# A change to a kernel

A Trainium2 kernel in Tile. Each change is traced through the code before it is run; then its result is given, and at the end why.

## The reference

~~~python
import math
import jax, jax.numpy as jnp
from jax import lax
import numpy as np
D_MODEL = 1024
BATCH = 1
SEQ = 512
DEPTH = 1
HEAD_DIM = 64
SWA_HEADS = 8
SWA_KV_HEADS = 2
SWA_GROUP = SWA_HEADS // SWA_KV_HEADS
WINDOW = 128
DIFF_HEADS = 4
DIFF_VDIM = 2 * HEAD_DIM
BLOCK = 128
D_FF = 2816
CONV_WIDTH = 3
RMS_EPS = 1e-6
NEG_INF = -1e30
SWA_Q = SWA_HEADS * HEAD_DIM
SWA_KV = SWA_KV_HEADS * HEAD_DIM
DIFF_QK = DIFF_HEADS * 2 * HEAD_DIM
DIFF_V = DIFF_HEADS * DIFF_VDIM
IN_COLS = SWA_Q + 2 * SWA_KV + 2 * DIFF_QK + DIFF_V + 2 * D_MODEL
kernel_name = "hybrid_swa_sink_diffattn_alibi_convffn_adaln"
def _rmsnorm(x, g):
    xf = x.astype(jnp.float32)
    y = xf * lax.rsqrt(jnp.mean(xf * xf, axis=-1, keepdims=True) + RMS_EPS)
    return (y * g.astype(jnp.float32)).astype(x.dtype)
def _alibi_slopes(n):
    return jnp.array([2.0 ** (-8.0 * (i + 1) / n) for i in range(n)], dtype=jnp.float32)
def _sliding_window_attention(q, k, v, sinks, slopes):
    b, s, _, d = q.shape
    nb = s // BLOCK
    qb = q.reshape(b, nb, BLOCK, SWA_KV_HEADS, SWA_GROUP, d)
    def with_prev(t):
        tb = t.reshape(b, nb, BLOCK, SWA_KV_HEADS, d)
        prev = jnp.concatenate([jnp.zeros_like(tb[:, :1]), tb[:, :-1]], axis=1)
        return jnp.concatenate([prev, tb], axis=2)
    kb, vb = with_prev(k), with_prev(v)
    scores = jnp.einsum('bnqkgd,bnskd->bnkgqs', qb, kb).astype(jnp.float32) * (d ** -0.5)
    qi = jnp.arange(BLOCK)[:, None]
    kj = jnp.arange(2 * BLOCK)[None, :]
    delta = qi + BLOCK - kj
    key_pos = jnp.arange(nb)[:, None, None] * BLOCK - BLOCK + kj[None]
    valid = (delta >= 0) & (delta < WINDOW) & (key_pos >= 0)
    bias = -slopes[:, :, None, None] * delta.astype(jnp.float32)
    scores = jnp.where(valid[None, :, None, None], scores + bias, NEG_INF)
    sink = jnp.broadcast_to(sinks.astype(jnp.float32).reshape(SWA_KV_HEADS, SWA_GROUP, 1, 1),
                            scores.shape[:-1] + (1,))
    probs = jax.nn.softmax(jnp.concatenate([scores, sink], axis=-1), axis=-1)[..., :-1]
    out = jnp.einsum('bnkgqs,bnskd->bnqkgd', probs.astype(v.dtype), vb)
    return out.reshape(b, s, SWA_HEADS * d)
def _diff_attention(q, k, v, lam, lam_init, subln_g, slopes):
    b, s = q.shape[:2]
    nb = s // BLOCK
    qb = jnp.moveaxis(q.reshape(b, nb, BLOCK, DIFF_HEADS, 2, HEAD_DIM), 1, 0)
    key_pos = jnp.arange(s)
    scale = HEAD_DIM ** -0.5
    def block_fn(args):
        qblk, n = args
        scores = jnp.einsum('bqhmd,bshmd->bhmqs', qblk, k).astype(jnp.float32) * scale
        q_pos = n * BLOCK + jnp.arange(BLOCK)
        delta = q_pos[:, None] - key_pos[None, :]
        scores = scores - slopes[:, None, None, None] * delta.astype(jnp.float32)
        scores = jnp.where(delta >= 0, scores, NEG_INF)
        p = jax.nn.softmax(scores, axis=-1)
        a = p[:, :, 0] - lam * p[:, :, 1]
        return jnp.einsum('bhqs,bshe->bqhe', a.astype(v.dtype), v)
    out = lax.map(block_fn, (qb, jnp.arange(nb)))
    out = jnp.moveaxis(out, 0, 1).reshape(b, s, DIFF_HEADS, DIFF_VDIM)
    out = _rmsnorm(out, subln_g) * (1.0 - lam_init)
    return out.reshape(b, s, DIFF_V)
def _conv_ffn(h, w_up, conv_w, conv_b, w_down):
    u = h @ w_up
    a, g = jnp.split(u, 2, axis=-1)
    s = a.shape[1]
    ap = jnp.pad(a, ((0, 0), (CONV_WIDTH - 1, 0), (0, 0)))
    a = ap[:, 0:s] * conv_w[0] + ap[:, 1:s + 1] * conv_w[1] + ap[:, 2:s + 2] * conv_w[2] + conv_b
    return (jax.nn.gelu(a, approximate=False) * g) @ w_down
def setup_inputs(seed: int = 0) -> dict:
    key = jax.random.key(seed)
    ks = jax.random.split(key, 20)
    nrm = lambda k, shape, s: jax.random.normal(k, shape, jnp.float32) * s
    D = D_MODEL
    return {
        "x": nrm(ks[0], (BATCH, SEQ, D), 1.0),
        "c": nrm(ks[1], (BATCH, D), 1.0),
        "w_ada": nrm(ks[2], (DEPTH, D, 6 * D), 0.5 * D ** -0.5),
        "b_ada": nrm(ks[3], (DEPTH, 6 * D), 0.02),
        "norm1_g": 1.0 + nrm(ks[4], (DEPTH, D), 0.02),
        "w_in": nrm(ks[5], (DEPTH, D, IN_COLS), D ** -0.5),
        "swa_sinks": nrm(ks[6], (DEPTH, SWA_HEADS), 1.0),
        "diff_lambda": nrm(ks[7], (DEPTH, 4, HEAD_DIM), 0.1),
        "diff_subln_g": 1.0 + nrm(ks[8], (DEPTH, DIFF_VDIM), 0.02),
        "w_branch_swa": nrm(ks[9], (DEPTH, SWA_Q, D), SWA_Q ** -0.5),
        "w_branch_diff": nrm(ks[10], (DEPTH, DIFF_V, D), DIFF_V ** -0.5),
        "w_out": nrm(ks[11], (DEPTH, D, D), D ** -0.5),
        "norm2_g": 1.0 + nrm(ks[12], (DEPTH, D), 0.02),
        "w_up": nrm(ks[13], (DEPTH, D, 2 * D_FF), D ** -0.5),
        "conv_w": nrm(ks[14], (DEPTH, CONV_WIDTH, D_FF), CONV_WIDTH ** -0.5),
        "conv_b": nrm(ks[15], (DEPTH, D_FF), 0.02),
        "w_down": nrm(ks[16], (DEPTH, D_FF, D), D_FF ** -0.5),
        "final_g": 1.0 + nrm(ks[17], (D,), 0.02),
    }
def reference(x, c, w_ada, b_ada, norm1_g, w_in, swa_sinks, diff_lambda, diff_subln_g,
              w_branch_swa, w_branch_diff, w_out, norm2_g, w_up, conv_w, conv_b, w_down, final_g):
    b, s, _ = x.shape
    sizes = [SWA_Q, SWA_KV, SWA_KV, DIFF_QK, DIFF_QK, DIFF_V, D_MODEL, D_MODEL]
    points = [int(p) for p in np.cumsum(sizes)[:-1]]
    slopes_swa = _alibi_slopes(SWA_HEADS).reshape(SWA_KV_HEADS, SWA_GROUP)
    slopes_diff = _alibi_slopes(DIFF_HEADS)
    cs = jax.nn.silu(c)
    for l in range(DEPTH):
        mod = cs @ w_ada[l] + b_ada[l]
        shift1, scale1, gate1, shift2, scale2, gate2 = [m[:, None, :] for m in jnp.split(mod, 6, axis=-1)]
        h = _rmsnorm(x, norm1_g[l]) * (1.0 + scale1) + shift1
        proj = h @ w_in[l]
        qa, ka, va, qd, kd, vd, ga, gd = jnp.split(proj, points, axis=-1)
        out_a = _sliding_window_attention(
            qa.reshape(b, s, SWA_HEADS, HEAD_DIM),
            ka.reshape(b, s, SWA_KV_HEADS, HEAD_DIM),
            va.reshape(b, s, SWA_KV_HEADS, HEAD_DIM),
            swa_sinks[l], slopes_swa)
        lam_init = 0.8 - 0.6 * math.exp(-0.3 * l)
        lp = diff_lambda[l].astype(jnp.float32)
        lam = jnp.exp(jnp.sum(lp[0] * lp[1])) - jnp.exp(jnp.sum(lp[2] * lp[3])) + lam_init
        out_d = _diff_attention(
            qd.reshape(b, s, DIFF_HEADS, 2, HEAD_DIM),
            kd.reshape(b, s, DIFF_HEADS, 2, HEAD_DIM),
            vd.reshape(b, s, DIFF_HEADS, DIFF_VDIM),
            lam, lam_init, diff_subln_g[l], slopes_diff)
        merged = (jax.nn.sigmoid(ga) * (out_a @ w_branch_swa[l])
                  + jax.nn.sigmoid(gd) * (out_d @ w_branch_diff[l]))
        x = x + gate1 * (merged @ w_out[l])
        h2 = _rmsnorm(x, norm2_g[l]) * (1.0 + scale2) + shift2
        x = x + gate2 * _conv_ffn(h2, w_up[l], conv_w[l], conv_b[l], w_down[l])
    return _rmsnorm(x, final_g)
_drawn_inputs = setup_inputs
def setup_inputs(seed=0):
    import zlib
    import numpy as np
    out = dict(_drawn_inputs(seed))
    spreads = {}
    factors = {'norm1_g': 8.0,
     'swa_sinks': 100.505,
     'diff_lambda': 3.973,
     'diff_subln_g': 27.309,
     'norm2_g': 8.0,
     'conv_b': 22.233,
     'final_g': 24.826}
    for name, (base, spread) in spreads.items():
        noise = np.random.default_rng([zlib.crc32(name.encode()), seed]).standard_normal(out[name].shape)
        drawn = base * np.exp(spread * noise) if base else spread * noise
        out[name] = __import__('jax').numpy.asarray(drawn.astype(out[name].dtype))
    for name, factor in factors.items():
        out[name] = (out[name] * factor).astype(out[name].dtype)
    return out
~~~

## The kernel

This version passes the check below. Parts that the changes do not touch are left out, as marked.

~~~python
from contextlib import ExitStack
import concourse.bass as bass
import concourse.tile as tile
from concourse import mybir
from concourse.masks import make_identity
from concourse._compat import with_exitstack
F32 = mybir.dt.float32
F32R = mybir.dt.float32r
AF = mybir.ActivationFunctionType
ALU = mybir.AluOpType
PSUM = bass.MemoryType.PSUM
P = 128
D = 1024
S = 512
KT = D // P
NT = S // P
DFF = 2816
FT = DFF // P
EPS = 1e-6
NEG = -1e30
LAM_INIT = 0.2
SWA_PAIRS = 4
DIFF_HEADS = 4
# ... lines 24 to 35 stand in the diff
@with_exitstack
def kernel_body(
    ctx: ExitStack,
    tc: tile.TileContext,
# ... lines 40 to 45 stand in the diff
    swa_sinks: bass.AP,
    diff_lambda: bass.AP,
    w_branch_swa: bass.AP,
    w_branch_diff: bass.AP,
    w_out: bass.AP,
    w_up: bass.AP,
    w_down: bass.AP,
    final_g: bass.AP,
    out: bass.AP,
):
# ... lines 56 to 58 left out
    def pool(name, bufs=1, space=None, stack=ctx):
        kw = {} if space is None else {"space": space}
        return stack.enter_context(tc.tile_pool(name=name, bufs=bufs, reuse_waits="tile", **kw))
    cpool = pool("const")
# ... lines 63 to 65 left out
    def bank(tag, bufs, shape, name, dt=F32):
# ... lines 67 to 71 left out
    def tbank(name, shape=(P, S)):
        return bank("t", 2, list(shape), name)
# ... lines 74 to 82 left out
    def split(hi, lo, src):
        nc.scalar.copy(hi, src)
        nc.vector.tensor_sub(lo, src, hi.bitcast(F32))
# ... lines 86 to 92 left out
                nc.tensor.matmul(o, lhs[a], rhs[b], start=start, stop=stop)
    ident = cpool.tile([P, P], F32, name="ident")
    make_identity(nc, ident)
    ones = cpool.tile([P, P], F32, name="ones")
    nc.gpsimd.memset(ones, 1.0)
    warm = cpool.tile([P, 1], F32, name="warm")
    nc.vector.memset(warm, 0.0)
# ... lines 100 to 107 stand in the diff
    blate, n1g, n2g = cols[:, 24:56], cols[:, 56:64], cols[:, 64:72]
    cv, sublnc = cols[:, 72:160], cols[:, 160:161]
    sink = cpool.tile([P, 8], F32, name="sink")
    lamv = cpool.tile([P, 4, 64], F32, name="lamv")
    def rstd_start(ssq, n, d, wpool, plus=None):
        ms = wpool.tile([P, n], F32, tag="rs_a", bufs=3, name="ms")
        if plus is None:
            nc.vector.tensor_scalar(ms, ssq, 1.0 / d, EPS, ALU.mult, ALU.add)
        else:
            nc.vector.scalar_tensor_tensor(ms, ssq, 1.0 / d, plus, ALU.mult, ALU.add)
        r0 = wpool.tile([P, n], F32, tag="rs_c", bufs=3, name="r0")
        nc.gpsimd.tensor_tensor(r0, ms, mhalf[:, :n], ALU.pow)
        return ms, r0
    def rstd_end(dst, ms, r0, n, wpool):
        t = wpool.tile([P, n], F32, tag="rs_b", bufs=3, name="rt")
        if n == 1:
            nc.vector.scalar_tensor_tensor(t, r0, r0, ms, ALU.mult, ALU.mult)
        else:
            nc.vector.tensor_mul(t, r0, r0)
            nc.vector.tensor_mul(t, t, ms)
        nc.vector.scalar_tensor_tensor(dst, t, -3.0, r0, ALU.add, ALU.mult)
    def rstd_m2(dst, ssq, n, d, wpool, plus=None):
        rstd_end(dst, *rstd_start(ssq, n, d, wpool, plus), n, wpool)
# ... lines 131 to 134 left out
    hTh, hTl = parts_of("h"), parts_of("l")
    p1 = ExitStack()
    pp = pool("p1", stack=p1)
    xT = big.tile([P, KT // 2, 2 * S], F32, tag="qa", name="xT")
    adaw, w0, wts = {}, {}, {}
    def load_ada(k):
        if k % 4 < 2:
            adaw[k] = big.tile([P, 2, D], F32, tag=("outh", "outl")[k % 4], name=f"adaw{k}")
# ... lines 143 to 149 stand in the diff
    def x_of(k):
# ... lines 151 to 158 stand in the diff
        load_w0(k)
    nc.sync.dma_start(sink, swa_sinks[0].partition_broadcast(P))
    nc.sync.dma_start(
        lamv.rearrange("p a b -> p (a b)"), diff_lambda[0].rearrange("a b -> (a b)").partition_broadcast(P)
    )
    acc = [sbank("aka"), sbank("aqa0"), sbank("aqa1"), fbank("av0"), fbank("av1"), vbank("ava"), tbank("av2"), tbank("av3")]
    FEATURES = {0: 0, 5: 1, 1: 2, 2: 3}
    TOKENS = {3: 0, 4: 1, 6: 2, 7: 3}
    man = ExitStack()
    man.enter_context(tc.manual_schedule(engines={nc.vector.engine, nc.scalar.engine, nc.tensor.engine, nc.gpsimd.engine}))
# ... lines 169 to 175 stand in the diff
    nc.vector.reciprocal(cs, cs)
    nc.vector.tensor_mul(cs, cs, ccol)
    csb = big.tile([P, D], F32, tag="row", name="csb")
    for hf in range(2):
        for k in range(4):
# ... lines 181 to 243 stand in the diff
        w, h = ((0, 0), (1, 0), (0, 1))[p]
        start, stop = k == 0 and p == 0, k == KT - 1 and p == 2
        ht = (hTh, hTl)[h][k]
        if i in FEATURES:
            c = FEATURES[i] * P
            nc.tensor.matmul(acc[i], wts[k][w][:, c : c + P], ht, start=start, stop=stop)
        else:
            t = TOKENS[i] * P
# ... lines 252 to 258 stand in the diff
                product(k, i, 0)
        elif part == 1:
# ... lines 261 to 268 stand in the diff
    for k in range(KT):
        n = k + 1
        mm_k(k, 0)
        if n < KT:
            split_hi(n)
# ... lines 274 to 281 stand in the diff
            h_low(n)
        mm_k(k, 2)
    qsc = cpool.tile([P, 4], F32, name="qsc")
    for i in range(4):
        nc.gpsimd.memset(qsc[0:64, i : i + 1], 2.0 ** (i - 2))
        nc.gpsimd.memset(qsc[64:128, i : i + 1], 2.0 ** (i + 2))
    dsw = cpool.tile([P, 256], F32, name="dsw")
# ... lines 289 to 291 left out
    ddf = cpool.tile([P, 512], F32, name="ddf")
# ... lines 293 to 298 left out
    at = ExitStack()
# ... lines 300 to 303 left out
    def evac(hi, lo, src, scale=None):
        if scale is None:
            nc.scalar.copy(hi, src)
            nc.vector.tensor_sub(lo, src, hi.bitcast(F32))
        else:
            nc.scalar.activation(hi, src, AF.Copy, scale=scale)
            nc.vector.scalar_tensor_tensor(lo, src, scale, hi.bitcast(F32), ALU.mult, ALU.subtract)
    def evac_q(i):
        evac(qa[:, i, 0], qa[:, i, 1], acc6[i], qsc[:, i : i + 1])
    evac(ka[:, 0], ka[:, 1], acc[0])
    evac(qa[:, 0, 0], qa[:, 0, 1], acc[1], qsc[:, 0:1])
    vv = [big.tile([P, DIFF_HEADS, S], F32R, tag=f"vv{g}", name=f"vv{g}") for g in "hl"]
    vaT = big.tile([P, S], F32, tag="sq2", name="vaT")
    def keep_v(i):
        t = TOKENS[i] * P
        evac(*(v[:, :, t : t + P] for v in vv), acc[i].rearrange("p (h d) -> p h d", d=P))
    keep_v(3)
    evac(qa[:, 1, 0], qa[:, 1, 1], acc[2], qsc[:, 1:2])
    keep_v(4)
    nc.scalar.copy(vaT, acc[5])
    keep_v(6)
    keep_v(7)
    def turn_va():
        pv = tbank("pva")
        for t in range(NT):
            nc.tensor.transpose(pv[:, t * P : (t + 1) * P], vaT[:, t * P : (t + 1) * P], ident)
        pv3 = pv.rearrange("p (t d) -> p t d", t=NT)
        for a, cc in ((0, 0), (64, 192)):
            evac(va[:, 0, :, cc : cc + 64], va[:, 1, :, cc : cc + 64], pv3[:, :, a : a + 64])
    with tc.issue_after(tiles[KT - 1, 0].ins):
        nsink = cpool.tile([P, 8], F32, name="nsink")
        nc.vector.tensor_scalar_mul(nsink, sink, -1.0)
    def load_tile(n, name):
        r = raw_tile([P, KT, P], name)
        nc.sync.dma_start(r, w_tiles[n])
        return split_pair(r, [P, KT, P], name)
    man = ExitStack()
    man.enter_context(tc.manual_schedule(engines={nc.tensor.engine}))
    units, loaded, later = [], [], []
    current, tick = [], [0]
    def prefetch(most=2):
        while units and len(loaded) < most:
            load, run = units.pop(0)
            loaded.append((load(), run))
    def fill(n):
        for _ in range(n):
            if not current:
                prefetch(2 if tick[0] else 1)
                if loaded:
                    wts, run = loaded.pop(0)
                    current.append(run(wts))
                    if tick[0]:
                        prefetch()
            if tick[0] in (2, 7):
                prefetch(1 if tick[0] == 2 else 2)
            if current:
                try:
                    next(current[0])
                except StopIteration:
                    current.clear()
# ... lines 364 to 369 left out
            if tick[0] >= ADA_START and tick[0] % ADA_EVERY == 0:
                next(ada, None)
    def after(n, fn):
        later.append([n, fn])
    def steps(o, wts, rhs, nk, k0=0, cl=slice(0, P)):
# ... lines 375 to 379 left out
    hT = (hTh, hTl)
    class Pair:
        pass
    def swa_scores(i, n0):
        if n0 == 0:
            c = pairs[i] = Pair()
            c.mx, c.nm, c.lsum, c.es = (
                ap.tile([P, 2, NT], F32, tag=t, bufs=2, name=f"{t}{i}") for t in ("mx", "nm", "lsum", "es")
            )
            c.sb = [ap.tile([P, 2, P], F32, tag="st0", bufs=2, name=f"st{i}_0")]
            c.sb += [ap.tile([P, 2, 256], F32, tag="st", bufs=ST, name=f"st{i}_{n}") for n in range(1, NT)]
# ... lines 391 to 393 left out
        for n in (n0, n0 + 1):
            w = P if n == 0 else 2 * P
            k0 = max(0, n - 1) * P
            qs, ks = slice(n * P, (n + 1) * P), slice(k0, k0 + w)
# ... lines 398 to 413 left out
    def swa_softmax(i):
        with tc.high_priority(offset=HP):
            c = pairs[i]
            for j in range(2):
# ... lines 418 to 420 left out
                nc.scalar.activation(c.es[:, j], c.nm[:, j], AF.Exp, bias=sink[:, h : h + 1])
                for n in range(NT):
                    w = P if n == 0 else 2 * P
                    nc.scalar.activation(
                        c.sb[n][:, j, :w], c.sb[n][:, j, :w], AF.Exp, bias=c.nm[:, j, n : n + 1], scale=slope,
# ... lines 426 to 429 left out
                for n in range(NT):
                    w = P if n == 0 else 2 * P
                    nc.vector.tensor_scalar_mul(c.sb[n][:, j, :w], c.sb[n][:, j, :w], c.lsum[:, j, n : n + 1])
    def swa_transpose(i, j):
# ... lines 434 to 436 left out
        for b in range(2):
            wb = 512 if b == 0 else 384
            tp = tbank(f"tp{i}_{j}_{b}")
            for m in range(wb // P):
                kb, n = 2 * b + m // 2, 2 * b + m // 2 + m % 2
                off = (kb - max(0, n - 1)) * P
                nc.tensor.transpose(tp[:, m * P : (m + 1) * P], c.sb[n][:, j, off : off + P], ident)
# ... lines 444 to 446 left out
    def swa_values(i):
        o = vbank(f"oa{i}")
        for j in range(2):
            ph, pl = pairs[i].pT[j]
            vs = slice(P * j, P * j + P)
# ... lines 452 to 461 left out
    def add_q(i):
        def q(wts):
            o = fbank(f"pqa{i}")
            yield from steps(o, wts, hT, KT)
            evac(qa[:, i, 0], qa[:, i, 1], o, qsc[:, i : i + 1])
        units.append((lambda: load_tile(TILE_QA + i, f"wqa{i}"), q))
    def add_head(h):
        def q(wts):
            t = heads[h] = ap.tile([P, 4, S], F32R, tag="qk", bufs=2, name=f"qk{h}")
            o = fbank(f"pq{h}")
            yield from steps(o, wts, hT, KT)
            evac(t[:, 0], t[:, 1], o, 2.0 ** (2 * h - 1))
        def k(wts):
            t = heads[h]
            o = fbank(f"pk{h}")
            yield from steps(o, wts, hT, KT)
            evac(t[:, 2], t[:, 3], o)
        for run, n in ((q, TILE_QD), (k, TILE_KD)):
            units.append((lambda n=n: load_tile(n + h, f"w{n}_{h}"), run))
    AW = 384
    def diff_scores(*ss):
        ops = []
        for s in ss:
            h, n = divmod(s, NT)
# ... lines 486 to 499 left out
        for s, sps, w in ops:
            h, n = divmod(s, NT)
# ... lines 502 to 511 left out
    def diff_softmax(s):
        with tc.high_priority(offset=HP):
            h, n = divmod(s, NT)
# ... lines 515 to 518 left out
            for m in range(2):
                nc.scalar.activation(
                    pm[m], pm[m], AF.Exp, bias=mx[:, m : m + 1], scale=slope, accum_out=lsum[:, m : m + 1]
# ... lines 522 to 527 left out
    def diff_transpose(s):
        h, n = divmod(s, NT)
        if n == 0:
            aTs[h] = [ap.tile([P, 1664], F32R, tag=g, bufs=2, name=f"{g}{h}") for g in ("aTh", "aTl")]
        tp = tbank(f"td{h}_{n}")
        for k in range(n + 1):
            nc.tensor.transpose(tp[:, k * P : (k + 1) * P], probs[s][:, k * P : (k + 1) * P], ident)
# ... lines 535 to 537 left out
    def diff_values(h):
        aTh, aTl = aTs[h]
        o = vbank(f"od{h}")
        for k in range(NT):
            q0 = k * P
            mm3(
                o[:, q0:], vv[0][:, h, k * P : (k + 1) * P], vv[1][:, h, k * P : (k + 1) * P],
                aTh[:, k * AW + q0 : k * AW + 512], aTl[:, k * AW + q0 : k * AW + 512],
                k == 0, k == NT - 1,
            )
        sq = big.tile([P, S], F32, tag="sq2", name=f"sq{h}")
        of = big.tile([P, S], F32, tag=("kvA", "kvB")[h % 2], name=f"of{h}")
        nc.scalar.activation(sq, o, AF.Square)
        nc.scalar.activation(of, o, AF.Copy, scale=sublnc)
        def stats():
            pss = tbank(f"pss{h}", (P, NT))
            for n in range(NT):
                nc.tensor.matmul(pss[:, n : n + 1], sq[:, n * P : (n + 1) * P], ones[:, 0:1], start=True, stop=True)
            rs = ap.tile([P, NT], F32, tag="drs", bufs=2, name=f"drs{h}")
            rstd_m2(rs, pss, NT, P, ap)
            def spread():
                rb = tbank(f"rb{h}")
                for n in range(NT):
                    nc.tensor.transpose(rb[:, n * P : (n + 1) * P], rs[:, n : n + 1].to_broadcast([P, P]), ident)
                nc.vector.tensor_mul(of, of, rb)
                split(vv[0][:, h], vv[1][:, h], of)
            after(NORM_LAG, spread)
        after(STAT_LAG, stats)
    late_mod = cpool.tile([P, 32], F32, name="late_mod")
    def ada_rows():
        for idx in range(32):
            r = raw_tile([P, D], f"ra{idx}")
            nc.sync.dma_start(r, w_ada_t[2 * D + idx * P : 2 * D + (idx + 1) * P, :])
            with tc.high_priority(offset=HP // 2) if tick[0] > ADA_EASY else ExitStack():
                nc.vector.tensor_tensor_reduce(r, r, csb, 1.0, 0.0, ALU.mult, ALU.add, late_mod[:, idx : idx + 1])
            yield
    pair_w = {}
    def add_gate_a(j):
        def gate(wts):
            o = fbank(f"pga{j}")
            yield from steps(o, wts, hT, KT)
            nc.scalar.activation(ta[:, j], o, AF.Tanh, scale=0.5)
        def load():
            if j % 2 == 0:
                r = raw_tile([P, 4, 2 * P], f"wba{j}")
                for a in range(2):
                    nc.sync.dma_start(
                        r[64 * a : 64 * a + 64],
                        wba[256 * a : 256 * a + 256, j * P : (j + 2) * P].rearrange("(i p) n -> p i n", p=64),
                    )
                pair_w["a"] = split_pair(r, [P, 4, 2 * P], f"wba{j}")
            return pair_w["a"]
        def branch(wts):
            o = fbank(f"pA{j}")
            rhs = [[outa[b][:, k] for k in range(4)] for b in range(2)]
            yield from steps(o, wts, rhs, 4, cl=slice(j % 2 * P, j % 2 * P + P))
            nc.vector.scalar_tensor_tensor(ta[:, j], ta[:, j], 1.0, o, ALU.add, ALU.mult)
        units.append((lambda: load_tile(TILE_GA + j, f"wga{j}"), gate))
        units.append((load, branch))
    pairs, firsts, scored, probs, aTs = {}, {}, {}, {}, {}
    ada = ada_rows()
    add_q(2)
    add_q(3)
# ... lines 601 to 606 stand in the diff
        fill(SWA_FILL[1])
        swa_scores(0, 2)
    with tc.issue_after(pairs[0].last.ins):
        swa_softmax(0)
        lp = cpool.tile([P, 2, 64], F32, name="lp")
        ls = cpool.tile([P, 2], F32, name="ls")
        nlam = cpool.tile([P, 1], F32, name="nlam")
# ... lines 614 to 620 left out
        fill(SWA_FILL[2] - 1)
    for i in range(SWA_PAIRS):
# ... lines 623 to 625 left out
        fill(SWA_FILL[3])
        swa_transpose(i, 0)
        fill(SWA_FILL[4])
# ... lines 629 to 631 left out
        fill(SWA_FILL[5])
        if more:
            swa_softmax(i + 1)
        fill(SWA_FILL[6])
        swa_values(i)
        fill(SWA_FILL[7])
    while units or loaded or current:
        fill(1)
    ta = big.tile([P, KT, S], F32, tag="qa", name="ta")
    for j in range(2):
        add_gate_a(j)
    diff_scores(0, 1)
    diff_softmax(0)
    diff_softmax(1)
# ... lines 646 to 656 stand in the diff
            diff_scores(*nxt)
        fill(DIFF_FILL[2])
        diff_transpose(s)
        for z in nxt:
            diff_softmax(z)
# ... lines 662 to 668 stand in the diff
    while units or loaded or current:
        fill(1)
    at.close()
    bp = pool("mlp")
    def gpart(i, shape, name, dt=F32):
        if i < 2:
            return big.tile(shape, dt, tag=("vvh", "vvl")[i], name=name)
        return bp.tile(shape, dt, tag=f"gT{i}", name=name)
    mg = [[bp.tile([P, 2, S], F32R, tag="gx", bufs=5, name=f"mg{i}{b}") for b in "hl"] for i in range(2)]
    mg += [[bp.tile([P, 2, S], F32R, tag="gx", bufs=5, name="mg2h"), bp.tile([P, 2, S], F32R, tag="y", name="mg2l")]]
    mg += [[bp.tile([P, 2, S], F32R, tag="fgb", name="mg3h"), gpart(5, [P, 2, S], "mg3l", F32R)]]
# ... lines 680 to 685 stand in the diff
            yield from steps(o, wts, hT, KT)
            tds[j] = tdall[:, j % 3]
            nc.scalar.activation(tds[j], o, AF.Tanh, scale=0.5)
        units.append((lambda: load_tile(TILE_GD + j, f"wgd{j}"), gate))
    def add_merge(j):
        def load():
            if j % 2 == 0:
                r = raw_tile([P, 4, 2 * P], f"wbd{j}")
                nc.sync.dma_start(r, wbd[:, j * P : (j + 2) * P].rearrange("(i p) n -> p i n", p=P))
                wb = gpart(3, [P, 2, 4, 2 * P], f"wbd{j}", F32R)
# ... lines 696 to 699 left out
        def branch(wts):
            o = sbank(f"pB{j}")
            rhs = [[vv[b][:, k] for k in range(4)] for b in range(2)]
            yield from steps(o, wts, rhs, 4, cl=slice(j % 2 * P, j % 2 * P + P))
# ... lines 704 to 707 left out
        units.append((load, branch))
    for j in range(KT):
# ... lines 710 to 712 left out
    add_merge(KT - 1)
    while units or loaded or current or later:
        fill(1)
    for _ in ada:
        fill(1)
    while later:
        fill(1)
    man.close()
    def brow(dst, src):
# ... lines 722 to 740 stand in the diff
    x1 = big.tile([P, NT, D], F32, tag="qa", name="x1")
    for t in range(NT):
        nc.sync.dma_start(x1[:, t], xd[t * P : (t + 1) * P, :])
    def eight(name):
        return [
            [tbank(name + "0"), tbank(name + "1")],
            [fbank(name + "2"), fbank(name + "3")],
# ... lines 748 to 750 left out
    def load_rows(src, k, name, gate):
        r = raw_tile([P, D], name)
        nc.sync.dma_start(r, src[k * P : (k + 1) * P, :])
        nc.vector.tensor_mul(r, r, gate)
        return split_pair(r, [P, D], name)
    def tok_proj(acc, lh, ll, wts, nk, done, half_done=None):
        def step(k, t, hfs=(0, 1)):
# ... lines 758 to 760 left out
            for hf in hfs:
                sl = slice(hf * S, (hf + 1) * S)
                nc.tensor.matmul(acc[t][hf], a, wh[:, sl], start=k == 0, stop=False)
                nc.tensor.matmul(acc[t][hf], a, wl[:, sl], start=False, stop=False)
            for hf in hfs:
                sl = slice(hf * S, (hf + 1) * S)
                nc.tensor.matmul(acc[t][hf], b, wh[:, sl], start=False, stop=k == nk - 1)
        for k in range(nk - TAIL):
            for t in range(NT):
                step(k, t)
        for t in range(NT):
            for hfs in ((0,), (1,)) if t == NT - 1 else ((0, 1),):
                for k in range(nk - TAIL, nk):
                    step(k, t, hfs)
                if half_done is not None:
                    half_done(t, hfs)
# ... lines 777 to 781 left out
    wo = [load_rows(wout, k, f"wo{k}", g1b) for k in range(KT)]
    def add_and_stat(acc, dst, x, wpool, name):
        ss = []
        for hf in range(2):
            sl = slice(hf * S, (hf + 1) * S)
            nc.vector.tensor_add(dst[:, sl], x[:, sl], acc[hf])
            sq = wpool.tile([P, S], F32, tag="sq2", bufs=1, name=f"sq{name}{hf}")
            s1 = wpool.tile([P, 1], F32, tag="ss2", bufs=8, name=f"ss{name}{hf}")
            nc.scalar.activation(sq, dst[:, sl], AF.Square, accum_out=s1)
            if hf == 0:
                nc.vector.tensor_scalar(s1, s1, 1.0 / D, EPS, ALU.mult, ALU.add)
            ss.append(s1)
        rs = wpool.tile([P, 1], F32, tag="rs2", bufs=4, name=f"rs{name}")
        rstd_m2(rs, ss[1], 1, D, wpool, plus=ss[0])
# ... lines 796 to 804 left out
    W, R = {}, {}
    def load_raw(dst, blocks):
        nc.sync.dma_start(dst, upblock(*blocks[0]))
        for blk in blocks[1:]:
            nc.gpsimd.dma_start(dst, upblock(*blk), accum_op=ALU.add)
        return dst
# ... lines 811 to 820 left out
    SRC = dict(p1="a11", m5="s1", m6="s1", p2="a12", m7="s3", p3="s1", p4="a22")
    def sum_w(J, name):
        src = R[J, SRC[name]]
        nc.vector.tensor_add(src, src, R[J, "a11" if name == "m6" else "a12"])
    def cast_w(J, name):
# ... lines 826 to 828 left out
        nc.scalar.copy(W[J, name][0], R[J, SRC[name]])
# ... lines 830 to 832 left out
    def prep(J, name, dst=None):
        if dst is not None:
            split(dst[0], dst[1], R[J, SRC[name]])
            W[J, name] = dst
# ... lines 837 to 845 left out
    st = gpart(3, [P, 2, 4, 256], "s1_t1")
# ... lines 847 to 864 left out
    def psum(J, name):
        if name in ("m5", "p3"):
            b, h = bV, J % 2
        elif name == "p2":
# ... lines 869 to 873 left out
    def mul_slot(J, name, us=(0, 1)):
# ... lines 875 to 877 left out
        for u in us:
            cu = slice(u * P, (u + 1) * P)
            for k in range(4):
                for x, (w, b) in enumerate(((wh, bh_), (wh, bl_), (wl, bh_))):
                    nc.tensor.matmul(
                        o[u], w[:, k, cu], b[:, k], start=name in ("p1", "m5", "p2") and k == 0 and x == 0,
                        stop=k == 3 and x == 2, skip_group_check=True,
                    )
    def conv_bias(J, u):
        j = 2 * J + u
        nc.scalar.activation(grow(j), av[J][:, u], AF.Identity, bias=cv[:, 66 + j : 67 + j], scale=cv[:, 44 + j : 45 + j])
# ... lines 889 to 898 left out
    def behind(J, name):
# ... lines 900 to 904 left out
        lo, hi = slice(0, H), slice(H, S)
        for u in range(2):
            cc = grow(2 * J + u)
            if name == "p1":
                nc.scalar.copy(a[:, u, lo], o[u])
            elif name == "m5":
                nc.scalar.copy(g2[:, u], o[u])
            elif name == "m6":
                nc.scalar.copy(a[:, u, hi], o[u])
            elif name == "p2":
                nc.vector.tensor_add(a[:, u, lo], a[:, u, lo], o[u])
            elif name == "m7":
                nc.vector.scalar_tensor_tensor(g2[:, u], g2[:, u], -1.0, o[u], ALU.mult, ALU.subtract)
            elif name == "p3":
                nc.vector.tensor_add(a[:, u, hi], a[:, u, hi], o[u])
            elif name == "p4":
                nc.vector.scalar_tensor_tensor(cc[:, lo], o[u], -1.0, cc[:, lo], ALU.mult, ALU.mult)
            elif name == "c22":
# ... lines 923 to 925 left out
    def out_step(t, k, hfs=(0, 1)):
        wh, wl = wo[k]
        a, b = (m[k][:, t * P : (t + 1) * P] for m in (mgh, mgl))
        for hf in hfs:
            sl = slice(hf * S, (hf + 1) * S)
            nc.tensor.matmul(oacc[t][hf], a, wh[:, sl], start=k == 0, stop=False)
            nc.tensor.matmul(oacc[t][hf], a, wl[:, sl], start=False, stop=False)
        for hf in hfs:
            sl = slice(hf * S, (hf + 1) * S)
            nc.tensor.matmul(oacc[t][hf], b, wh[:, sl], start=False, stop=k == KT - 1)
    ssq, r2, xns = {}, {}, {}
    def add_x(t, hf):
        sl = slice(hf * S, (hf + 1) * S)
        nc.vector.tensor_add(x1[:, t, sl], x1[:, t, sl], oacc[t][hf])
    def square2(t, hfs=(0, 1)):
        for hf in hfs:
            sq = big.tile([P, S], F32, tag="sq2", name=f"sqo{t}{hf}")
            ssq[t, hf] = bp.tile([P, 1], F32, tag="ss2", bufs=8, name=f"sso{t}{hf}")
            nc.scalar.activation(sq, x1[:, t, hf * S : (hf + 1) * S], AF.Square, accum_out=ssq[t, hf])
    def norm_a(t):
        nc.vector.tensor_scalar(ssq[t, 0], ssq[t, 0], 1.0 / D, EPS, ALU.mult, ALU.add)
        r2[t] = rstd_start(ssq[t, 1], 1, D, bp, plus=ssq[t, 0])
# ... lines 948 to 954 left out
    def norm_halves(t, rs):
        nc.vector.tensor_scalar_mul(xns[t][:, :S], x1[:, t, :S], rs)
        nc.scalar.activation(xns[t][:, S:], x1[:, t, S:], AF.Copy, scale=rs)
    def turn2(t, g):
        tp = tbank(f"th{t}_{g}", (P, 2, 256))
        for kk in range(2):
            for u in range(2):
                nc.tensor.transpose(
                    tp[:, kk, u * P : (u + 1) * P], xns[t + u][:, (2 * g + kk) * P : (2 * g + kk + 1) * P], ident
                )
        return tp
    def mod_one(dst, tp, g, kk, on_vector=False):
        k = 2 * g + kk
        if on_vector:
            nc.vector.tensor_scalar(dst[:, kk], tp[:, kk], a2c[:, k : k + 1], s2c[:, k : k + 1], ALU.mult, ALU.add)
        else:
            nc.scalar.activation(dst[:, kk], tp[:, kk], AF.Identity, bias=s2c[:, k : k + 1], scale=a2c[:, k : k + 1])
    def ks(g):
        return slice(2 * (g % 2), 2 * (g % 2) + 2)
    def early(g, part):
        src = (b11, b21)[g // 2][:, ks(g)]
        hi, lo = bh[:, g // 2, ks(g)], bl[:, g // 2, ks(g)]
        if part == "act":
            mod_one(src, tps[g], g, 0)
        elif part == "vec":
            mod_one(src, tps[g], g, 1, True)
        elif part == "hi":
            nc.scalar.copy(hi, src)
        else:
            nc.vector.tensor_sub(lo, src, hi.bitcast(F32))
    def hi_t(i, src, q=slice(0, 4)):
        nc.scalar.copy(tt[i][:, 0, q], src[:, q])
    def lo_t(i, src, q=slice(0, 4)):
        nc.vector.tensor_sub(tt[i][:, 1, q], src[:, q], tt[i][:, 0, q].bitcast(F32))
    for k in range(KT - TAIL):
        for t in range(NT):
            out_step(t, k)
    last = range(KT - TAIL, KT)
# ... lines 993 to 995 left out
    def hi_early(i):
        nc.scalar.copy(W[1, f"p{i}"][0], R[1, f"a1{i}"])
# ... lines 998 to 1001 left out
    lo_early(1, slice(0, 4))
# ... lines 1003 to 1058 left out
    bt = gpart(4, [P, 2, 4, 256], "braw2")
# ... lines 1060 to 1251 left out
    def add_s4(g):
        sl = slice(*grp[g])
        nc.vector.tensor_sub(s4[:, sl], s2[:, sl], ablock(g, 1, 0))
    def add_s3(g):
        nc.vector.tensor_sub(ablock(g, 0, 1), s2[:, slice(*grp[g])], ablock(g, 1, 1))
    passes = [
        ("m1", dX, chained, lambda g: ablock(g, 0, 0), (0, 1), add_s2),
        ("m5", dZ, chained, lambda g: ablock(g, 0, 1), (1, 1), add_s4),
        ("m6", dY, chained, lambda g: s2[:, slice(*grp[g])], (1, 0), add_s3),
        ("p2", dX, streamed, lambda g: ablock(g, 1, 0), None, None),
        ("p3", dZ, seconds, lambda g: s4[:, slice(*grp[g])], (0, 1), None),
# ... lines 1263 to 1267 left out
    def square(t, hf):
        sq = big.tile([P, S], F32, tag="sq2", name=f"sqd{t}{hf}")
        s1 = bp.tile([P, 1], F32, tag="ss2", bufs=8, name=f"ssd{t}{hf}")
        nc.scalar.activation(sq, x1[:, t, hf * S : (hf + 1) * S], AF.Square, accum_out=s1)
        parts[t, hf] = s1
    def stat_start(t):
        a, b = parts[t, 0], parts[t, 1]
        nc.vector.tensor_scalar(a, a, 1.0 / D, EPS, ALU.mult, ALU.add)
        parts[t] = rstd_start(b, 1, D, bp, plus=a)
# ... lines 1277 to 1284 left out
    def after_pass(name):
        V = nc.vector
        two = range(2)
        if name == "m1":
            for u in two:
                nc.scalar.copy(m1[:, u], dX[u])
        elif name == "m6":
# ... lines 1292 to 1299 left out
        elif name == "m7":
# ... lines 1301 to 1314 left out
        elif name == "p3":
# ... lines 1316 to 1326 left out
        elif name == "p2":
# ... lines 1328 to 1336 left out
    def last_mul(u, sl=slice(0, S)):
        nc.vector.tensor_mul(m1[:, u, sl], dW[u][:, sl], gate(0)[:, sl])
    def last_add(u, sl=slice(0, S)):
        nc.vector.tensor_add(res(2 + u, 0)[:, sl], res(2 + u, 0)[:, sl], m1[:, u, sl])
        sq = big.tile([P, S], F32, tag="sq2", name=f"sqe{u}_{sl.start}")
        s1 = bp.tile([P, 1], F32, tag="ss2", bufs=8, name=f"sse{u}_{sl.start}")
        nc.scalar.activation(sq[:, sl], res(2 + u, 0)[:, sl], AF.Square, accum_out=s1)
        return s1
    def last_gain(u, sl=slice(0, S)):
        nc.vector.tensor_mul(m1[:, u, sl], res(2 + u, 0)[:, sl], fgb[:, sl])
    def partial(s1, plus=EPS):
        nc.vector.tensor_scalar(s1, s1, 1.0 / D, plus, ALU.mult, ALU.add)
# ... lines 1349 to 1352 left out
    def last_scale2(u, rs, q):
        nc.scalar.activation(res(2 + u, 1), e2[:, u], AF.Copy, scale=rs)
        q.dma_start(od[(2 + u) * P : (3 + u) * P, S:], res(2 + u, 1))
    def last_rows(todo):
# ... lines 1357 to 1360 left out
        c0, c1 = slice(0, H), slice(H, S)
# ... lines 1362 to 1364 left out
        for sl in (c0, c1):
            for g in todo:
                multiply(len(passes) - 1, g, 1, sl)
        for u in range(2):
            nc.scalar.activation(x1[:, u], x1[:, u], AF.Copy, scale=stat_end(u))
# ... lines 1370 to 1374 left out
        r0 = rstd_start(s0, 1, D, bp, plus=part[0])
# ... lines 1376 to 1378 left out
        rstd_end(rs0, *r0, 1, bp)
# ... lines 1380 to 1382 left out
        r1 = rstd_start(s2, 1, D, bp, plus=s1)
# ... lines 1384 to 1407 left out
    def multiply(i, g, u, sl=slice(0, S)):
# ... lines 1409 to 1411 left out
        cu = slice(u * P, (u + 1) * P)
        for q in range(n):
            first_mm = name in first and g == 0 and q == 0
            last_mm = g == len(grp) - 1 and q == n - 1
            for x, (a, b) in enumerate(((ah, wh), (ah, wl), (al, wh))):
                nc.tensor.matmul(
                    bank2[u][:, sl], a[:, q, cu], b[:, q, sl], start=first_mm and x == 0, stop=last_mm and x == 2,
                    skip_group_check=name not in first,
# ... lines 1420 to 1424 left out
    for i in range(len(passes)):
# ... lines 1426 to 1431 left out
            for u in range(2):
                multiply(i, g, u)
        if tail:
            last_rows(range(NG - tail, NG))
        else:
            tasks = after_pass(passes[i][0])
            if i < 2:
# ... lines 1439 to 1445 stand in the diff
def kernel(**inputs):
    import numpy as _np
    import concourse.bacc as _bacc
    from concourse.bass_utils import run_bass_kernel_spmd as _run
    nc = _bacc.Bacc("TRN2", target_bir_lowering=False, num_devices=1)
    arrays, args = {}, []
    by_column = [
        _np.asarray(inputs[name]).reshape(-1, P).T
        for name in ("c", "b_ada", "norm1_g", "norm2_g", "conv_w", "conv_b", "diff_subln_g")
    ]
    laid = dict(inputs)
# ... lines 1457 to 1462 stand in the diff
        [w[:, 512:768], qa[:, 0], qa[:, 1], w[:, 1792:2304]], axis=1
    ).reshape(KT, P, D)
    rest = _np.concatenate([qa[:, 2], qa[:, 3], w[:, 768:1792], w[:, 2304:]], axis=1)
    laid["w_tiles"] = rest.reshape(KT, P, -1, P).transpose(2, 1, 0, 3)
    for name in _INS:
        a = _np.ascontiguousarray(laid[name])
        arrays[f"in_{name}_dram"] = a
        args.append(nc.dram_tensor(f"in_{name}_dram", a.shape, mybir.dt.from_np(a.dtype), kind="ExternalInput").ap())
    for i, (shape, dtype) in enumerate(_OUTS):
        dt = mybir.dt.from_np(_np.dtype(dtype))
# ... lines 1473 to 1477 left out
~~~

## The check

Each version is built for the chip and then run in the instruction-level simulator with its race detector on. The run must end, and the outputs must be finite and agree with the reference within bounds. A version can fail by a data race, a semaphore race, a deadlock, NaN or inf, wrong values, a read of memory that it has not written, or a refusal by the build. The simulator fills memory that was never written with NaN and refuses most reads of bytes that still belong to an earlier tile. Tile gives a tile its slot at its first write; tiles of one tag take their slots in the order in which the code first writes them, while other ready work may be reordered; a deadlock over slots is found when the kernel is built.

## Change 1, to the kernel above

~~~diff
--- before.py
+++ after.py
@@ -24,12 +24,13 @@
 WB = 3
 HP = 100000
 ST = 6
-ADA_EVERY = 8
+ADA_EVERY = 7
 ADA_EASY = 20
-ADA_START = 4
+ADA_START = 16
+G1_AT = 12
 STAT_LAG = 10
 NORM_LAG = 16
-SWA_FILL = (2, 2, 5, 2, 2, 2, 2, 3)
+SWA_FILL = (0, 3, 6, 2, 2, 2, 2, 3)
 DIFF_FILL = (3, 2, 4, 2)
 NCOL = 161
 TILE_QA, TILE_QD, TILE_KD, TILE_GA, TILE_GD = -2, 2, 6, 10, 18
@@ -40,6 +41,7 @@
     x: bass.AP,
     x_t: bass.AP,
     columns: bass.AP,
+    w_ada_0: bass.AP,
     w_ada_t: bass.AP,
     w_first: bass.AP,
     w_tiles: bass.AP,
@@ -100,8 +102,6 @@
     nc.scalar.activation(warm, warm, AF.Exp)
     mhalf = cpool.tile([P, 4], F32, name="mhalf")
     nc.gpsimd.memset(mhalf, -0.5)
-    zeros = cpool.tile([P, NT], F32, name="zeros")
-    nc.gpsimd.memset(zeros, 0.0)
     cols = cpool.tile([P, NCOL], F32, name="cols")
     nc.scalar.dma_start(cols, columns)
     ccol, bsh, bsc1 = cols[:, 0:8], cols[:, 8:16], cols[:, 16:24]
@@ -143,7 +143,8 @@
         else:
             adaw[k] = pp.tile([P, 2, D], F32, tag="adaw", bufs=2, name=f"adaw{k}")
         for j in range(2):
-            nc.sync.dma_start(adaw[k][:, j], w_ada_t[(1 - j) * D + k * P : (1 - j) * D + (k + 1) * P, :])
+            src = w_ada_t[(1 - j) * D + k * P : (1 - j) * D + (k + 1) * P, :] if k or j else w_ada_0
+            nc.sync.dma_start(adaw[k][:, j], src)
     def load_w0(k):
         w0[k] = raw_tile([P, D], f"w0_{k}")
         nc.sync.dma_start(w0[k], w_first[k])
@@ -151,8 +152,7 @@
         return xT[:, k // 2, k % 2 * S : k % 2 * S + S]
     for p in range(KT // 2):
         nc.sync.dma_start(xT[:, p], x_t[p])
-        if p == 2:
-            load_ada(0)
+    load_ada(0)
     load_w0(0)
     for k in range(1, KT):
         load_ada(k)
@@ -169,7 +169,7 @@
     def keep_warm(n):
         for i in range(n):
             nc.tensor.matmul(acc[5][:, :P], ones, ones, start=True, stop=True)
-    keep_warm(4)
+    keep_warm(10)
     cs = cpool.tile([P, 8], F32, name="cs")
     nc.scalar.activation(cs, ccol, AF.Exp, scale=-1.0)
     nc.vector.tensor_scalar_add(cs, cs, 1.0)
@@ -181,63 +181,71 @@
             nc.tensor.transpose(
                 acc[hf][:, k * P : (k + 1) * P], cs[:, 4 * hf + k : 4 * hf + k + 1].to_broadcast([P, P]), ident
             )
-        nc.scalar.copy(csb[:, hf * S : (hf + 1) * S], acc[hf])
     nc.vector.tensor_scalar_add(bsc1, bsc1, 1.0)
     nc.vector.tensor_scalar_mul(n1g, n1g, -0.5)
     nc.vector.tensor_scalar_mul(sublnc, sublnc, -0.5 * (1.0 - LAM_INIT))
     cb = cpool.tile([P, 8], F32, name="cb")
     nc.vector.tensor_mul(cb, bsc1, n1g)
-    mods = {}
+    nc.vector.tensor_copy(csb[:, :S], acc[0])
+    mods = {k: pp.tile([P, 16], F32, tag="mod", bufs=3, name=f"mod{k}") for k in range(KT)}
     def mod_rows(k, j):
-        if k not in mods:
-            mods[k] = pp.tile([P, 16], F32, tag="mod", bufs=3, name=f"mod{k}")
         a = adaw[k][:, j]
         nc.vector.tensor_tensor_reduce(a, a, csb, 1.0, 0.0, ALU.mult, ALU.add, mods[k][:, 2 + j : 3 + j])
-    def mod_end(k):
+    def mod_end(k, sums):
         m = mods[k]
-        nc.scalar.activation(m[:, 0:1], m[:, 2:3], AF.Identity, bias=cb[:, k : k + 1], scale=n1g[:, k : k + 1])
-        nc.scalar.activation(m[:, 1:2], m[:, 3:4], AF.Identity, bias=bsh[:, k : k + 1])
+        nc.scalar.activation(m[:, 0:1], sums[0], AF.Identity, bias=cb[:, k : k + 1], scale=n1g[:, k : k + 1])
+        nc.scalar.activation(m[:, 1:2], sums[1], AF.Identity, bias=bsh[:, k : k + 1])
     def split_hi(k):
         pl, nb = (wp, WB) if k % 2 == 0 else (pp, 2)
         wts[k] = [pl.tile([P, D], F32R, tag=g, bufs=nb, name=f"{g}0{k}") for g in ("whi", "wlo")]
         nc.scalar.copy(wts[k][0], w0[k])
     def split_lo(k):
         nc.vector.tensor_sub(wts[k][1], w0[k], wts[k][0].bitcast(F32))
-    stat = acc[6][:, 0:NT]
-    nc.tensor.matmul(stat, ones, zeros, start=True, stop=True)
-    def sums(sq):
-        for c in range(2):
-            for t in range(NT):
-                nc.tensor.matmul(
-                    stat[:, t : t + 1], sq[:, c, t * P : (t + 1) * P], ones[:, 0:1], start=False, stop=True,
-                    skip_group_check=True,
-                )
+    NB = 48
+    def head_mod():
+        for a in range(KT):
+            nc.tensor.matmul(
+                acc[3][:, :NB], adaw[0][:, 0, a * P : (a + 1) * P], cs[:, a : a + 1].to_broadcast([P, NB]),
+                start=a == 0, stop=a == KT - 1,
+            )
+    stat = acc[6][:, : NT * NB].rearrange("p (t n) -> p t n", n=NB)
+    zeros = pp.tile([P, NT * NB], F32, name="zeros")
+    nc.gpsimd.memset(zeros, 0.0)
+    keep_warm(2)
+    nc.tensor.matmul(acc[6][:, : NT * NB], ones, zeros, start=True, stop=True)
+    def sums(p):
+        for t in range(NT):
+            nc.tensor.matmul(
+                stat[:, t], sqs[p][:, t * P : (t + 1) * P], ones[:, :NB], start=False, stop=True,
+                skip_group_check=True,
+            )
+    sqs = [pp.tile([P, 2 * S], F32, tag="sq", bufs=4, name=f"sq{p}") for p in range(KT // 2)]
     for p in range(KT // 2):
-        sq = pp.tile([P, 2, S], F32, tag="sq", bufs=2, name=f"sq{p}")
-        if p < 3:
-            nc.scalar.activation(sq.rearrange("p c s -> p (c s)"), xT[:, p], AF.Square)
-        else:
-            mod_rows(0, 0)
-            nc.scalar.activation(sq[:, 0], xT[:, p, :S], AF.Square)
-            nc.vector.tensor_mul(sq[:, 1], xT[:, p, S:], xT[:, p, S:])
-        sums(sq)
-        keep_warm(4)
-    ms, r0 = rstd_start(stat, NT, D, pp)
+        nc.scalar.activation(sqs[p], xT[:, p], AF.Square)
+        if p == 1:
+            nc.scalar.copy(csb[:, S:], acc[1])
+        nc.vector.tensor_add(sqs[p][:, :S], sqs[p][:, :S], sqs[p][:, S:])
+        sums(p)
+    ms, r0 = rstd_start(stat[:, :, 0], NT, D, pp)
+    head_mod()
     mod_rows(0, 1)
     rst = pp.tile([P, NT], F32, name="rst")
     rstd_end(rst, ms, r0, NT, pp)
-    mod_end(0)
+    keep_warm(2)
     split_hi(0)
+    mod_end(0, [acc[3][:, 0:1], mods[0][:, 3:4]])
     for t in range(NT):
         nc.tensor.transpose(acc[7][:, t * P : (t + 1) * P], rst[:, t : t + 1].to_broadcast([P, P]), ident)
     rstb = pp.tile([P, S], F32, name="rstb")
     hfs, tiles = {}, {}
-    def scale_x(k):
-        nc.vector.tensor_mul(x_of(k), x_of(k), acc[7] if k == 0 else rstb)
-    def h_tile(k):
-        hfs[k] = pp.tile([P, S], F32, tag="hf", bufs=2, name=f"hf{k}")
-        for dst in (hTh[k], hfs[k]):
-            tiles[k] = nc.scalar.activation(dst, x_of(k), AF.Identity, bias=mods[k][:, 1:2], scale=mods[k][:, 0:1])
+    ALL = slice(0, S)
+    def scale_x(k, sl=ALL):
+        nc.vector.tensor_mul(x_of(k)[:, sl], x_of(k)[:, sl], (rstb if k else acc[7])[:, sl])
+    def h_tile(k, which, sl=ALL):
+        if k not in hfs:
+            hfs[k] = pp.tile([P, S], F32, tag="hf", bufs=2, name=f"hf{k}")
+        dst = (hTh[k], hfs[k])[which]
+        tiles[k] = nc.scalar.activation(dst[:, sl], x_of(k)[:, sl], AF.Identity, bias=mods[k][:, 1:2], scale=mods[k][:, 0:1])
     def h_low(k):
         tiles[k, 0] = nc.vector.tensor_sub(hTl[k], hfs[k], hTh[k].bitcast(F32))
     def product(k, i, p):
@@ -252,7 +260,7 @@
             nc.tensor.matmul(acc[i], ht[:, t : t + P], wts[k][w][:, S:], start=start, stop=stop)
     def mm_k(k, part):
         if k < KT - 1:
-            for i in range(8):
+            for i in (3, 4, 6, 0, 1, 2, 5, 7) if k == 0 else range(8):
                 product(k, i, part)
         elif part == 0:
             for i in range(8):
@@ -261,8 +269,11 @@
             for i in range(8):
                 product(k, i, 1)
                 product(k, i, 2)
-    scale_x(0)
-    h_tile(0)
+    keep_warm(4)
+    for sl in (slice(0, S // 2), slice(S // 2, S)):
+        scale_x(0, sl)
+        h_tile(0, 0, sl)
+    h_tile(0, 1)
     nc.scalar.copy(rstb, acc[7])
     split_lo(0)
     h_low(0)
@@ -274,8 +285,9 @@
             scale_x(n)
             mod_rows(n, 0)
             mod_rows(n, 1)
-            mod_end(n)
-            h_tile(n)
+            mod_end(n, [mods[n][:, 2 + j : 3 + j] for j in range(2)])
+            for x in range(2):
+                h_tile(n, x)
         mm_k(k, 1)
         if n < KT:
             split_lo(n)
@@ -601,6 +613,7 @@
     add_head(0)
     add_head(1)
     with tc.issue_after(tiles[KT - 1].ins):
+        prefetch(1)
         fill(SWA_FILL[0])
     swa_scores(0, 0)
     with tc.issue_after(pairs[0].last.ins):
@@ -646,11 +659,14 @@
     fill(DIFF_FILL[0])
     for s in range(4 * DIFF_HEADS):
         h, n = divmod(s, NT)
-        if n == 0 and 0 < h < 3:
-            add_head(h + 1)
-        elif s == 12:
-            add_gate_a(2)
-            add_gate_a(3)
+        if n == 3 and h < 2:
+            waiting = units[:]
+            units.clear()
+            add_head(h + 2)
+            units.extend(waiting)
+        if n == 0 and h:
+            for j in ((2,), (3,), (4, 5))[h - 1]:
+                add_gate_a(j)
         fill(DIFF_FILL[1])
         nxt = {0: (), 1: (s + 1,), 2: (s + 1,), 3: (s + 1, s + 2)}[n] if s < 15 else ()
         if nxt:
@@ -662,7 +678,7 @@
         if n == 0 and h:
             diff_values(h - 1)
             fill(DIFF_FILL[3])
-    for j in range(4, KT):
+    for j in range(6, KT):
         add_gate_a(j)
     fill(1)
     diff_values(DIFF_HEADS - 1)
@@ -680,6 +696,19 @@
     mgh, mgl = ([mg[k // 2][b][:, k % 2] for k in range(KT)] for b in range(2))
     tdall = gpart(2, [P, 3, S], "tdall")
     tds = {}
+    g1b = gpart(4, [P, D], "g1b")
+    g1c, s2c, a2c, g2c = (late_mod[:, 8 * i : 8 * i + 8] for i in range(4))
+    nc.vector.tensor_add(g1c, g1c, blate[:, 0:8])
+    nc.vector.tensor_scalar_mul(g1c, g1c, 0.5)
+    def spread_half(dst, src, name, hf):
+        pr = tbank(f"{name}{hf}")
+        for k in range(4):
+            nc.tensor.transpose(pr[:, k * P : (k + 1) * P], src[:, 4 * hf + k : 4 * hf + k + 1].to_broadcast([P, P]), ident)
+        nc.scalar.copy(dst[:, hf * S : (hf + 1) * S], pr)
+    def spread_rows(dst, src, name):
+        for hf in range(2):
+            spread_half(dst, src, name, hf)
+    after(G1_AT, lambda: spread_rows(g1b, g1c, "pg1"))
     def add_gate_d(j):
         def gate(wts):
             o = fbank(f"pgd{j}")
@@ -722,19 +751,9 @@
         nc.gpsimd.dma_start(dst, src.partition_broadcast(P))
     TAIL = 3
     xnp = [gpart(i, [P, 2, D], f"xn{i}") for i in range(2)]
-    g1b = gpart(4, [P, D], "g1b")
-    nc.vector.tensor_add(late_mod, late_mod, blate)
-    g1c, s2c, a2c, g2c = (late_mod[:, 8 * i : 8 * i + 8] for i in range(4))
-    nc.vector.tensor_scalar_mul(g1c, g1c, 0.5)
+    nc.vector.tensor_add(late_mod[:, 8:], late_mod[:, 8:], blate[:, 8:])
     nc.vector.scalar_tensor_tensor(a2c, a2c, 1.0, n2g, ALU.add, ALU.mult)
     nc.vector.tensor_scalar_mul(a2c, a2c, -0.5)
-    def spread_rows(dst, src, name):
-        for hf in range(2):
-            pr = tbank(f"{name}{hf}")
-            for k in range(4):
-                nc.tensor.transpose(pr[:, k * P : (k + 1) * P], src[:, 4 * hf + k : 4 * hf + k + 1].to_broadcast([P, P]), ident)
-            nc.scalar.copy(dst[:, hf * S : (hf + 1) * S], pr)
-    spread_rows(g1b, g1c, "pg1")
     g2row = big.tile([P, D], F32, tag="row", name="g2row")
     spread_rows(g2row, g2c, "pg2")
     g2b = [g2row[:, hf * S : (hf + 1) * S] for hf in range(2)]
@@ -1439,7 +1458,7 @@
                 for _ in tasks:
                     pass
 _INS = [
-    "x", "x_t", "columns", "w_ada_t", "w_first", "w_tiles", "swa_sinks", "diff_lambda",
+    "x", "x_t", "columns", "w_ada_0", "w_ada_t", "w_first", "w_tiles", "swa_sinks", "diff_lambda",
     "w_branch_swa", "w_branch_diff", "w_out", "w_up", "w_down", "final_g",
 ]
 _OUTS = [((1, 512, 1024), "float32")]
@@ -1457,6 +1476,8 @@
     laid["columns"] = _np.concatenate(by_column, axis=1)
     laid["w_ada_t"] = _np.asarray(inputs["w_ada"])[0].T
     laid["x_t"] = _np.asarray(inputs["x"])[0].T.reshape(KT // 2, 2, P, S).transpose(0, 2, 1, 3)
+    ada = _np.asarray(inputs["w_ada"])[0].reshape(KT, P, -1, P)
+    laid["w_ada_0"] = ada[:, :, KT].transpose(1, 0, 2).reshape(P, D)
     w = _np.asarray(inputs["w_in"])[0]
     qa = w[:, :512].reshape(D, 2, 4, 64).transpose(0, 2, 1, 3).reshape(D, 4, P)
     laid["w_first"] = _np.concatenate(
~~~

### Trace

1. The hunks, in order.
   - Constants: `ADA_EVERY` 7, `ADA_START` 16, `G1_AT` 12, `SWA_FILL` (0, 3, 6, ...).
   - New input `w_ada_0`; the small `zeros` leaves `cpool`.
   - `load_ada(0)` takes `w_ada_0` for j=0 and moves behind all of `x_t`.
   - `keep_warm` counts change. `csb` is filled by Vector from acc[0] and by Scalar from acc[1].
   - `mods` is made up front. `head_mod` uses acc[3][:, :48]. `stat` is acc[6][:, :192], tag `sq` has 4 buffers, and `zeros` is in `pp`.
   - `scale_x` and `h_tile` work by slices; the k=0 product order changes.
   - `prefetch(1)` stands before `fill(0)`.
   - Heads 2 and 3 are queued at s=3 and s=7, and the gates are spread differently.
   - `g1b`/`g1c` move before the merge, through `after(G1_AT, ...)`. `_INS` and `laid` gain the new array.

2. Does `w_ada_0` match `head_mod`? `reshape(KT, P, -1, P)[:, :, KT]` takes columns 1024..1151, the first block of scale1. After the transpose, partition p and column a*128+c hold w[a*128+p, 1024+c]. `cs[:, a]` holds silu(c) at a*128+p. The eight matmuls give the sum for each c on its partition, with start at a=0 and stop at a=7. This equals what `mod_rows(0, 0)` gave. `_INS` and the parameters have the same order.

3. Who writes the operands of the head? `csb[:, :S]` is written by Vector and `csb[:, S:]` by Scalar at p=1, both before `mod_rows(0, 1)` reads. `mods[0][:, 3:4]` is written there and column 2 is not read for k=0, since `sums[0]` is acc[3]. Scalar may read PSUM. The eight `mods` tiles on three slots get slots at first write, in k order, so no early claim blocks.

4. Is the statistic right? The first matmul starts over 4*48=192 columns with zeros, setting those bits in acc[6]. Each later `start=False` matmul writes 48 of those columns, so it adds, as the Trainium skill's PSUM page states. Vector adds the two halves of `sqs[p]` before `sums(p)`. `stat[:, :, 0]` is [P, 4]. The four `sqs` each have a slot.

5. Space in `pp`: `sq` grows by 8 KiB and `zeros` by 768 bytes. The later attention pool's printed tags include `st` 12 KiB, `st0` 2 KiB, `qk` 16 KiB and `aTh`/`aTl` 26 KiB, with further tiles unseen, against about 55 KiB in `pp`. The total cannot be formed; nothing printed points to an overflow.

6. The k=0 product order (3, 4, 6, 0, 1, 2, 5, 7) keeps one group per bank, and each start comes from its own k=0, p=0. acc[3] and acc[7] have Scalar or Vector readers traced before the overwrite, and Tile tracks them. The half slices of `scale_x(0)` cover 0..511, and both targets of `h_tile` are filled before `h_low(0)`.

7. Is gate1 complete when `g1c` is used? Rows 0..7 run at ticks 21, 28, ..., 70. The SWA phase has about 53 ticks and the diff loop 105 more, so they come before `at.close()`. The later `late_mod[:, 8:]` add excludes g1c. `g1b` is first written through `after(12)`, ahead of `wo`. That closes in the printed lines.

8. The queue of fills: are heads 2 and 3 complete when `diff_scores` asks? The body of `steps` is left out. Its use (`yield from steps(...)` and then an evacuation) fits one yield per k, making 9 ticks for nk=8 and 5 for nk=4, the last one doing the evacuation. The numbers before the SWA loop, `fill(3)` and `fill(6 - 1)`, are near one such unit. This count is an inference, so the other case is taken in step 11.

9. Diff phase on 9/5 ticks. After `fill(3)` and s=0..2 at 2+4 each, 21 ticks are gone. ga0 takes 1-9, its branch 10-14, ga1 15-23, its branch 24-28. At s=3 head 2 goes first in `units`: q 29-37, k 38-46. Its scores are traced at s=7 after `fill(2)`. The ticks are s=3: 6, s=4: 8, s=5: 6, s=6: 6, s=7: 2, so tick 49. 46 is before 49, and head 2 closes.

10. Head 3. At s=4 gate 2 was appended. At tick 47, the last of s=6, ga2 has become current and its branch is already in `loaded`. At s=7 `waiting = units[:]` only overtakes what is still in `units`, so ga2 (47-55) and its branch (56-60) stay ahead. Then q3 takes 61-69 and k3 70-78. Scores for s=12 and 13 are traced at s=11 after `fill(2)`: 47+6+8+6+6+2=75. `evac(t[:, 2], t[:, 3], o)` of head 3 would come at 78. `heads[3]` exists, with its q part written at 69, so Python raises nothing, but the key parts have no writer before the reading matmuls. Tag `qk` has two slots, so those bytes are head 1's old keys. In the old code head 3 was queued alone at s=8 and had 22 ticks for 18 of work; the extra gate removes that room.

11. On 8/4 ticks instead, head 3 is in time: 5 left of gate 2 plus 16 gives 21 against 28. Another margin then shrinks. The loop's 105 ticks use up all 104 queued, and gates 6 and 7 leave 24-1=23 ticks after `diff_values(3)`. `spread` for head 3 falls at about 10+16=26, after `at.close()`, and reads `rs` from the closed pool `ap`. The old code had 47 ticks there. On 9/5 ticks this place closes, with about 42 ticks.

12. `prefetch(1)` before `fill(0)` only loads and splits unit q2, and the following fills take it from `loaded`. It closes.

13. Weighing: the head arithmetic, space and gate1 changes close as far as printed. The riskiest change is the queue order in the diff loop. On the likelier tick count the keys of head 3 are read three ticks before they are written, in trace order, which no semaphore can mend. The forecast is a read of unwritten or earlier-tile bytes, with doubt resting on the left-out body of `steps`.

Verdict before the run: it reads memory that it has not written, or goes out of bounds (chance of passing: 42 in 100).

### Result

The version passed the check. It also gave the right result on a Trainium2 chip.

## Why change 1 passed

A near version gave wrong values:

~~~text
output 0 (1, 512, 1024): relative error 4.769e-01 (under 2e-2 is asked for); farthest at (0, 303, 326): 94.09748840332031 for -104.02577209472656
~~~

From that version to this one:

~~~diff
--- before.py
+++ after.py
@@ -210,9 +210,12 @@
             )
     stat = acc[6][:, : NT * NB].rearrange("p (t n) -> p t n", n=NB)
-    keep_warm(3)
+    zeros = pp.tile([P, NT * NB], F32, name="zeros")
+    nc.gpsimd.memset(zeros, 0.0)
+    keep_warm(2)
+    nc.tensor.matmul(acc[6][:, : NT * NB], ones, zeros, start=True, stop=True)
     def sums(p):
         for t in range(NT):
             nc.tensor.matmul(
-                stat[:, t], sqs[p][:, t * P : (t + 1) * P], ones[:, :NB], start=p == 0, stop=p == KT // 2 - 1,
+                stat[:, t], sqs[p][:, t * P : (t + 1) * P], ones[:, :NB], start=False, stop=True,
                 skip_group_check=True,
             )
~~~

The place most easily broken is the variance sum. Four 48-column groups, `stat[:, t]` for t = 0 to 3, share bank acc[6] and stay open together across p = 0 to 3.

The near version used `start=p == 0` for each. By the Trainium skill's PSUM page, such a matmul clears the written bits of the whole 2 KiB bank in the quadrants it writes, not only of its own columns. At p=0 the start for t=3 came last, so at p=1 groups 0, 1 and 2 overwrote their p=0 sums, and only group 3 added. Tokens 0 to 383 lost two of the eight 128-feature chunks from their sum of squares. The farthest error, at token 303, lies in group 2. That fits, though one location does not prove the mechanism. With `skip_group_check=True` on these matmuls nothing refused the overwrite, and the shortened sums were still finite written values.

Here `nc.tensor.matmul(acc[6][:, : NT * NB], ones, zeros, start=True, stop=True)` clears the bank once, writes zeros and sets the bits of all 192 columns. Every later matmul has `start=False` and adds. No `keep_warm` call stands between this matmul and the last `sums(p)`, and those calls write acc[5] in any case. The parent kernel had the same protection over `NT` columns. The simulator passed it, and a separate chip run gave the right result.

The trace in hindsight. Step 10 went wrong. It claimed the keys of head 3 had "no writer before the reading matmuls". That rests on step 8's 9/5 ticks, an inference about `steps` that step 13 turned into the forecast. Its own arithmetic gives tick 78 against 75, a margin of three over several units. With one tick fewer per unit the keys arrive in time, as step 11 found. The printed lines therefore could not carry a definite failure, and the pass rules out the late write that was forecast.

Step 11's other suspicion assumed that `spread` reading `rs` after `at.close()` is a fault. No printed rule or message establishes that. The pass shows no failure there, but the actual tick count is not printed.

Step 4 was right: one start over 192 columns, then adds. It did not ask what a start per `stat[:, t]` would do, which is the danger the near version shows.

To carry over. When several accumulation groups in one PSUM bank and quadrant are interleaved, check that one start precedes all of them (or, on trn2, that a memset to 0 does and none of them has a start) and that no later one falls while they are open. Columns which such a start did not write are overwritten by their first matmul, since their bits are clear. A schedule fault that turns on a few ticks of an unprinted generator should stay a possibility and not become the forecast.
